# A change to a kernel

A Trainium2 kernel in raw Bass. Each change is traced through the code before it is run; then its result is given, and at the end why.

## The inputs

From the reference program:

~~~python
D_MODEL = 1024
BATCH = 1
SEQ = 512
DEPTH = 2
GRID_W = 64
CTX_LEN = 256
N_MIXERS = 2
N_GLA_LAYERS = (DEPTH + 1) // 2
N_MLA_LAYERS = DEPTH // 2
EPS = 1e-6
GLA_HEADS = 4
GLA_DK = D_MODEL // 2 // GLA_HEADS
GLA_DV = D_MODEL // GLA_HEADS
GLA_GATE_RANK = 16
GLA_GATE_NORMALIZER = 16.0
GLA_CHUNK = 64
GLA_IN = 2 * GLA_HEADS * GLA_DK + 2 * GLA_HEADS * GLA_DV
MLA_HEADS = 8
MLA_NOPE = 128
MLA_ROPE = 64
MLA_QK = MLA_NOPE + MLA_ROPE
MLA_V = 128
MLA_Q_RANK = 384
MLA_KV_RANK = 256
MLA_DOWN = MLA_Q_RANK + MLA_KV_RANK + MLA_ROPE
ROPE_THETA = 10000.0
ROPE_FREQS = MLA_ROPE // 4
Q_BLOCK = 128
D_FF = 2816
CONV_W = 3
HEAD_DIM = 64
SWA_Q_HEADS = 8
SWA_KV_HEADS = 2
WINDOW = 128
BLOCK = 128
DIFF_HEADS = 4
DIFF_QK_DIM = 64
DIFF_V_DIM = 2 * DIFF_QK_DIM
D_FF_2 = ((8 * D_MODEL // 3 + 127) // 128) * 128
CONV_WIDTH = 3
NEG = -1e30
SWA_Q = SWA_Q_HEADS * HEAD_DIM
SWA_KV = SWA_KV_HEADS * HEAD_DIM
DIFF_Q = DIFF_HEADS * 2 * DIFF_QK_DIM
DIFF_V = DIFF_HEADS * DIFF_V_DIM
def setup_inputs(seed=0):
    out = dict(first_inputs(seed))
    for name, value in second_inputs(seed + 1).items():
        if name != "x":
            out[name + "_2"] = value
    return out
def setup_inputs(seed=0):
    import zlib
    import numpy as np
    out = dict(_drawn_inputs(seed))
    spreads = {}
    factors = {'gla_gate_b': 4.126,
     'gla_out_norm': 4.358,
     'mla_q_lora_norm': 8.0,
     'mla_kv_lora_norm': 3.168,
     'mla_q_norm': 8.0,
     'mla_k_norm': 8.0,
     'ffn_conv_b': 3.029,
     'qn_a_2': 8.0,
     'kn_a_2': 8.0,
     'sink_2': 8.0,
     'qn_b_2': 5.516,
     'kn_b_2': 5.922,
     'lk2_2': 4.175,
     'subln_2': 3.916,
     'g_ffn_2': 3.25,
     'conv_b_2': 4.673}
    for name, (base, spread) in spreads.items():
        noise = np.random.default_rng([zlib.crc32(name.encode()), seed]).standard_normal(out[name].shape)
        drawn = base * np.exp(spread * noise) if base else spread * noise
        out[name] = __import__('jax').numpy.asarray(drawn.astype(out[name].dtype))
    for name, factor in factors.items():
        out[name] = (out[name] * factor).astype(out[name].dtype)
    return out
~~~

## The kernel

This version passes the check below. Parts that the changes do not touch are left out, as marked.

~~~python
from contextlib import ExitStack
import numpy as np
import concourse.bass as bass
from concourse import mybir
F32 = mybir.dt.float32
F32R = mybir.dt.float32r
I32 = mybir.dt.int32
ALU = mybir.AluOpType
ACT = mybir.ActivationFunctionType
AX = mybir.AxisListType
P = 128
D = 1024
DT = D // P
NX, NC_ = 512, 256
NT = NX + NC_
SEG_X, SEG_C = (0, NX), (NX, NT)
# ... lines 17 to 22 stand in the diff
FH = FT // 2
CHUNK = 64
GH = 4
# ... lines 26 to 29 left out
ARENA = 32768
# ... lines 31 to 34 left out
FFN_T = (33, 135)
PACKED = ((0, 25), (93, 136), (195, 229), (289, 323))
LN_EXP_SET = 6
# ... lines 38 to 77 left out
def wait(eng, point):
    if point is not None:
        eng.wait_ge(*point)
class Counts:
    def __init__(self, sems):
        self.sems, self.n, self.passed = sems, {k: 0 for k in sems}, []
    def at(self, name, lag=0, on=None):
        v = self.n[name] - lag
        return (self.sems[on or name], v) if v > 0 else None
    def next(self, name, by=1):
        self.n[name] += by
        return self.at(name)
    def out(self, name, by=1):
        self.n[name] += by
        self.passed = [*self.passed[-1:], self.at(name)]
        return self.sems[name], by
# ... lines 94 to 110 left out
    for half in range(2):
# ... lines 112 to 130 left out
        for part in range(2):
# ... lines 132 to 205 left out
    def normed(dst, gain, dmas=1):
        return dict(kind="norm", k=8, dmas=dmas, segs=ONLY_X, half=True, dim=64, gain=gain, dst=dst, rope=dst)
    def turned(dst, pitch):
        return dict(kind="turn", k=8, dmas=1, segs=ONLY_X, dst=dst, pitch=pitch)
# ... lines 210 to 215 left out
def build(nc, A, out):
    ctx = ExitStack()
    with ctx:
# ... lines 219 to 224 left out
        AR = sb("arena_r", [P, ARENA], F32R)
        WL = sb("w_lo", [P, RING], F32R)
        WH = sb("w_hi", [P, RING], F32R)
        X = sb("X", [P, DT, NT])
        T = sb("temps", [P, 6, NT])
        SQSUM = sb("square_sum", [P, NT])
        CF = sb("fixed_constants", [P, C_FIX])
        CP = sb("phase_constants", [P, PC])
        MOD = sb("modulation", [P, 2 * 48 * 2])
        GAIN = sb("norm_gains", [P, 64])
        CS = sb("silu_c", [P, 2 * DT + 30])
        ADA_IN = sb("modulation_weights", [P, 1024])
        ST = sb("row_stats", [P, 64])
# ... lines 238 to 245 left out
        def v_(name, i=0, n=1):
            return VT[:, col[name] + i:col[name] + i + n]
# ... lines 248 to 250 left out
        START = [0]
# ... lines 252 to 263 left out
        PS = ctx.enter_context(nc.psum_tensor("psum", [P, 8, 512], F32))
        PSF = PS[:, :, :].rearrange("p b n -> p (b n)")
        HALF = NT // 2
        def seg_n(s):
            return s[1] - s[0]
        def pair(q):
            return PSF[:, q * 1024 + 128:q * 1024 + 128 + NT]
        def flat(q):
            return PSF[:, q * 1024:q * 1024 + NT]
        def pieces(segs):
            if segs is SHIFTED:
                return ((0, HALF), (HALF, HALF + 2))
            if segs is SHIFTED_X:
                return ((0, NX // 2), (NX // 2, NX // 2 + 2))
            return ((0, HALF), (HALF, HALF)) if segs is ALL else ((0, NX),)
# ... lines 279 to 284 stand in the diff
            if segs is ALL:
                return pair((t + upper) % slots)
            if slots == 4:
                return PS[:, upper + t % 4, :]
            return PS[:, (upper + 2 * (t - upper)) % 4, :] if upper else PS[:, 2 * (t % 2), :]
        def raw(t):
# ... lines 291 to 297 left out
        def r_(start, size):
            return AR[:, start:start + size]
        def hi_of(nt):
            return lambda k, a=0, n=None: r_(k * nt + a, n or nt)
        def lo_of(nt):
            return lambda k, a=0, n=None: r_(8 * nt + k * nt + a, n or nt)
# ... lines 304 to 309 left out
        MIX_BLOCKS, FFN_BLOCKS, FFN_LEAD = 32, 48, 4
        C_ROWS, MIX0 = (28672, 29216), 24576
        def ada_block(b):
            if b < MIX_BLOCKS:
                return f_(MIX0 + b % 4 * 1024, 1024)
# ... lines 315 to 327 stand in the diff
        def halves(ap):
            return ap.rearrange("p (a b) -> p a b", a=2)
        RS = X[:, 0:2, NX:NT]
        SCALED = [ADA_IN[:, 0:NX], ADA_IN[:, NX:2 * NX]]
        QA0, KA0, VA0, QB0, KB0, VB0, PT2, E2 = 8192, 10240, 10752, 11264, 13312, 15360, 17408, 19456
        names = """setup_dma x_in0 x_in1 x_in2 x_in3 x_in4 x_in5 x_in6 x_in7 pc_dma w_in0 w_in1 w_in2 w_in3 w_in4 w_in5 ada_in0 ada_in1 ada_in2 ada_in3 ada_in4 ada_in5 ada_in6 ada_in7 rows_in rows_silu block_in0 block_in1 block_in2 block_in3 late_in0 late_in1 out_dma w2_dma
            vt_in ready act_own dve_own w_hi w_lo lin_done free_a free_v
# ... lines 335 to 341 stand in the diff
        def conv_col(kind, l, tap, part, half, i):
            if kind == 1:
                return v_("conv_w", l * 132 + tap * 44 + part * FT + half * FH + i)
# ... lines 345 to 376 left out
        LATENTS = ((3, NX, LC0, 384, CNQ0), (2, NT, LC0 + 3 * NX, 256, CN0), (1, NT, LC0 + 3 * NX + 2 * NT, 64, None))
        E1 = [T[:, 2 + n, :] for n in range(4)]
        KV_ROOT, KPE_ROOT, KPE_SQ = (f_(a, NT) for a in (6144, 9216, 8448))
# ... lines 380 to 394 left out
        BAND = 9
        def band_step(n):
# ... lines 397 to 405 stand in the diff
        @block.sync
        def _(sp):
            C = Counts(sems)
            def load(t):
                if FREED[t] > 0:
                    sp.wait_ge(sems["lin_done"], FREED[t])
                src = weights[START[t]:START[t + 1]].rearrange("(p n) -> p n", p=P)
                sp.dma_start(raw(t), src).then_inc(*C.out(f"w_in{t % N_IN}", 16))
            sp.dma_start(VT[:, :], A["vectors"]).then_inc(*C.out("vt_in", 16))
            xt = A["xt"].rearrange("p (k n) -> p k n", n=NT)
            for k in range(DT):
                sp.dma_start(X[:, k, :], xt[:, k, :]).then_inc(*C.out(f"x_in{k}", 16))
# ... lines 418 to 451 left out
                    sp.wait_ge(sems["rope_made"], MLA_ROPES)
# ... lines 453 to 459 left out
        def _(pool):
            C = Counts(sems)
            pool.dma_start(CF[:, :], const[:, 0:C_FIX]).then_inc(*C.out("setup_dma", 16))
            def swap_rows(to, dst, landed):
                for row in range(2):
                    pool.dma_start(to[row:P:2, :], AF[1 - row:P:2, dst:dst + NX]).then_inc(*C.out(landed, 16))
            def swap(dst, made, turned):
                pool.wait_ge(sems["tail_made"], made)
                if turned >= 2:
                    pool.wait_ge(sems["rope_made"], turned)
                swap_rows(ROTATED[turned % 2], dst, f"rot_in{turned % 2}")
            pool.wait_ge(sems["kpe_made"], 1)
# ... lines 472 to 482 left out
        @block.tensor
        def _(pe):
# ... lines 485 to 496 stand in the diff
                    if ready is not None:
                        pe.wait_ge(*ready(k))
                    c = slice(k * P, (k + 1) * P)
                    for t in tiles:
                        if inside is not None and k == 0:
                            pe.wait_ge(sems["w_lo"], t + 1)
                        for a, (w, x) in enumerate(((w_hi(t), hi), (w_hi(t), lo), (w_lo(t), hi))):
                            for s, m in pieces(segs):
                                last = mm(lin_at(t, segs, slots, upper)[:, s:s + m], w[:, c], x(k, s, m),
# ... lines 506 to 511 stand in the diff
                        between(k)
            def progress(name, n):
                base = C.n[name]
                C.n[name] += n
                return lambda k: (sems[name], base + k + 1)
            def norm_sum(segs, at=None):
                dst = at if at is not None else pair(C.n["lin_done"] % 4) if segs is ALL else PS[:, 4, :]
                pe.wait_ge(*C.next("sq_added", 6))
                for s, n in pieces(segs):
                    mm(dst[:, s:s + n], ones, SQSUM[:, s:s + n], start=True, stop=False)
                pe.wait_ge(*C.next("res_sq", 8))
                for s, n in pieces(segs):
                    last = mm(dst[:, s:s + n], ones, T[:, 5, s:s + n], start=False, stop=True)
                last.then_inc(*C.out("sum_done"))
# ... lines 526 to 607 left out
                def at(d, t):
                    return PS[:, d, t * P:(t + 1) * P] if t < 4 else PS[:, 2, d * 256 + (t - 4) * P:d * 256 + (t - 3) * P]
# ... lines 610 to 666 left out
            def residual(segs, hi, lo, ready=None, first=1, upper=0, between=None, inside=None):
                linear(first, segs, hi, lo, "free_v", 4, ready, between, upper, inside)
                for _ in range(first, 8):
                    linear(1, segs, hi, lo, "free_v", 4, upper=upper)
            pe.wait_ge(*C.at("o_taken"))
            residual(ALL, lambda k, a, n: r_(y_tile(k // 2, k % 2) + a, n), lambda k, a, n: r_(r_tile(k // 2, k % 2) + a, n),
                     yr, 2, 3, between=last_head)
            raw_hi = lambda k, a, n: r_(RAW0 + k * NX + a, n)
# ... lines 675 to 691 stand in the diff
                def __init__(self):
                    self.n = 0
                def stage2(self, spec, behind):
                    par = self.n % 2
                    self.n += 1
                    pe.wait_ge(*C.at("free_a", lag=behind))
                    wait(pe, C.at("tail_sum", lag=1, on="tail_made"))
# ... lines 699 to 707 left out
                    last.then_inc(*C.out("tail_sum"))
            def pipeline(specs, lin):
                tail = Tail()
                for n in range(len(specs) + 1):
                    if n < len(specs):
# ... lines 713 to 722 stand in the diff
                if m == 2:
                    pe.wait_ge(*C.next("kpe_squared"))
                    pe.wait_ge(sems["rs_made"], ROOTS_AHEAD + 1)
                else:
                    pe.wait_ge(*C.next("lat_sum"))
                segs = ONLY_X if m == 0 else ALL
                dst = PS[:, 4, :] if m == 0 else pair(2)
                src = KPE_SQ if m == 2 else SQSUM
                for s, n in pieces(segs):
                    last = mm(dst[:, s:s + n], blk if m == 2 else ones, src[:, s:s + n], start=True, stop=True)
                last.then_inc(*C.out("sum_done"))
# ... lines 734 to 753 left out
                    pe.wait_ge(sems["rs_made"], ROOTS_AHEAD + 2)
            pipeline(specs, lin)
            pe.wait_ge(*C.at("tail_sum", on="tail_made"))
            pe.wait_ge(sems["rope_made"], MLA_ROPES)
# ... lines 758 to 824 left out
                        pe.wait_ge(sems["tail_rs"], normed + sum(s["kind"] == "norm" for s in specs[:n + 1]))
                    else:
                        pe.wait_ge(sems["tail_made"], tails + n + 1)
# ... lines 828 to 843 left out
                        pe.wait_ge(sems["rope_made"], turns + 5)
                        pe.wait_ge(sems["tail_made"], tails + 6)
# ... lines 846 to 883 left out
                        pe.wait_ge(sems["rope_made"], turns + 10 + j)
# ... lines 885 to 982 left out
        def _(act):
            C = Counts(sems)
            eps = CF[:, C_LAM + 5:C_LAM + 6]
            def step(out_, in_, func, signal, after=None, **kw):
                wait(act, after or C.before_last())
                act.activation(out_, in_, func, **kw).then_inc(*C.out(signal))
            def load_set(which):
                act.add_instruction(mybir.InstLoadActFuncSet(name=nc.get_next_instruction_name(), act_func_set_id=which))
            def inverse_root(dst, src, dim, signal):
                step(dst, src, ACT.Ln, "act_own", scale=1.0 / dim, bias=eps)
                step(dst, dst, ACT.Exp, signal, after=C.at("act_own"), scale=-0.5)
            def split_to(last):
                while C.n["w_hi"] <= min(last, N_TILES - 1):
                    t = C.n["w_hi"]
                    act.wait_ge(sems[f"w_in{t % N_IN}"], 16 * (t // N_IN + 1))
                    step(w_hi(t), raw(t), ACT.Copy, "w_hi")
# ... lines 999 to 1005 left out
            def norm(segs, shift, dim=D, splits=((2, 2),)):
                t, nt = C.n["lin_done"], width(segs)
                load_set(LN_EXP_SET)
                act.wait_ge(*C.next("sum_done"))
                inverse_root(T[:, 2, 0:nt], pair(t % 4) if segs is ALL else PS[:, 4, :], dim, "rs_made")
                for after, n in splits:
                    if after < 0:
                        split_to(t + n)
                for k in range(DT):
                    act.wait_ge(*C.next("t_made"))
                    for s in segs:
                        step(r_(k * nt + s[0], seg_n(s)), T[:, (0, 1, 3)[k % 3], s[0]:s[1]], ACT.Identity,
                             "h_hi" if s is segs[-1] else "act_own", bias=shift(k, s))
# ... lines 1019 to 1053 stand in the diff
            def square(m, x, nt, added, ready):
                wait(act, ready)
                if m >= 3:
                    act.wait_ge(sems["sq_added"], added + m - 2)
                step(T[:, 4 + m % 2, 0:nt] if m else SQSUM[:, 0:nt], x, ACT.Square, "res_sq")
            def ffn_up(kind, l, half, segs):
                nt = width(segs)
                for i in range(FH):
                    raw = kind == 2
                    for part in range(2):
                        t = ahead()
# ... lines 1065 to 1075 stand in the diff
                    if kind == 1 or raw:
                        act.wait_ge(*C.next("prod_made"))
                    if kind == 2:
                        act.wait_ge(*C.next("free_v"))
# ... lines 1080 to 1086 stand in the diff
                for half in range(2):
                    ffn_up(kind, l, half, segs)
                    residual(segs, half == 1 and not last, gain if half == 1 else None)
# ... lines 1090 to 1098 left out
            def mod_shift(l, kind):
                base = l * 96 + (0 if kind == 0 else 24) * 2
                return lambda k, s: MOD[:, base + 2 * k + (0 if s is SEG_X else 1):base + 2 * k + (0 if s is SEG_X else 1) + 1]
# ... lines 1102 to 1170 left out
                    step(r_(y_tile(h, v), NT), GATED[v], ACT.Copy, "h_hi")
            def taken(h):
                act.wait_ge(*C.next("o_done"))
                for n in range(2):
                    step(T[:, 4 + n, :], PSF[:, n * NT:(n + 1) * NT], ACT.Copy, "o_taken")
            def normed(h):
# ... lines 1177 to 1182 left out
                for t in range(NTT):
                    step(normed_piece(t), normed_piece(t), ACT.Identity, "on_made", after=C.at("act_own") if t == 0 else None,
                         scale=ST[:, 8 + t:9 + t])
            keys_turned(0)
            for h in range(GH):
# ... lines 1188 to 1192 left out
                taken(h)
                if h + 1 < GH:
# ... lines 1195 to 1202 stand in the diff
                    if n < len(specs):
                        par, sp_ = n % 2, specs[n]
                        t = ahead()
                        act.wait_ge(*C.at("lin_done"))
                        wait(act, C.at("tail_sum", on="tail_made"))
                        src, nt = lin_at(t, sp_["segs"], slots), width(sp_["segs"])
# ... lines 1209 to 1213 left out
                    if n >= 1:
                        par, sp_ = (n - 1) % 2, specs[n - 1]
                        C.n["tail_sum"] += 1
                        if sp_["kind"] == "norm":
                            act.wait_ge(*C.at("tail_sum"))
                            nt = width(sp_["segs"])
                            src = pair(2 + par) if sp_["segs"] is ALL else PS[:, 4 + 2 * par, :]
# ... lines 1221 to 1265 left out
            def exps(n):
                b = n % 2
                act.wait_ge(*C.next("nm_made"))
                step(E1[n % 4], flat(2 + b), ACT.Exp, "e_made", scale=SC,
                     bias=ST[:, 16 * b + 1:16 * b + 2], accum_out=ST[:, 16 * b + 2:16 * b + 3])
# ... lines 1271 to 1276 left out
            for p in range(18):
                for s in (2 * p, 2 * p + 1):
                    if s < 32:
                        exps(s)
                    if 2 <= s < 34:
# ... lines 1282 to 1289 stand in the diff
                factor()
                act.wait_ge(*C.next("lam_sum"))
# ... lines 1292 to 1294 left out
                def squared(n):
                    act.wait_ge(*C.next("raw_scaled"))
                    if n >= 2:
                        act.wait_ge(sems["tail_sum"], summed + n - 1)
                    step(T[:, n % 2, 0:NX], T[:, 2 + n % 2, 0:NX], ACT.Square if specs[n]["kind"] == "norm" else ACT.Copy, "free_a")
                def tail_root(n):
                    if specs[n]["kind"] != "norm":
                        return
                    act.wait_ge(sems["tail_sum"], summed + n + 1)
                    if n >= 2:
                        act.wait_ge(sems["tail_made"], tails + n - 1)
# ... lines 1306 to 1357 left out
                def taken(j):
                    act.wait_ge(*C.next("pv_done"))
                    if j == 3:
                        step(T[:, 1, 0:NX], PS[:, 2, :], ACT.Square, "od_made")
                    step(T[:, 0, 0:NX], PS[:, 2, :], ACT.Copy, "act_own")
                    if j < 3:
                        step(T[:, 1, 0:NX], PS[:, 2, :], ACT.Square, "od_made")
                def rooted(j):
                    act.wait_ge(*C.next("sum_done"))
                    inverse_root(T[:, 2, 0:NX], PS[:, 0 if j == 3 else 2, :], P, "sub_rs")
                def outputs(j):
                    act.wait_ge(*C.next("t_made"))
# ... lines 1370 to 1381 left out
                    if n > 4 and n % 4 == 3:
                        outputs(n // 4 - 1)
# ... lines 1384 to 1391 stand in the diff
            def step(op, signal, *args, after=None, **kw):
                wait(dve, after or C.before_last())
                op(*args, **kw).then_inc(*C.out(signal))
            tt, stt, ts, cp = dve.tensor_tensor, dve.scalar_tensor_tensor, dve.tensor_scalar, dve.tensor_copy
            def split_to(last):
                while C.n["w_lo"] <= min(last, N_TILES - 1):
                    t = C.n["w_lo"]
                    dve.wait_ge(sems["w_hi"], t + 1)
                    step(tt, "w_lo", w_lo(t), raw(t), w_hi(t).bitcast(F32), ALU.subtract)
            def ahead():
                t = C.n["lin_done"]
# ... lines 1403 to 1440 stand in the diff
                    dve.wait_ge(*C.next("res_sq"))
                step(tt, "sq_added", SQSUM[:, 0:nt], SQSUM[:, 0:nt], T[:, 4 + m % 2, 0:nt], ALU.add, after=C.at("sq_added"))
            def modulation(b):
                rows, late = vector_rows(b), b >= MIX_BLOCKS
# ... lines 1445 to 1447 left out
                for s in (1, 0) if rows < 64 else (0,):
                    dst = ada_block(b) if s == 0 else scratch.rearrange("p a n -> p (a n)")[:, 0:1024]
                    step(dve.tensor_tensor_reduce, "dve_own" if s else "mod_made", dst, ada_block(b), f_(C_ROWS[late] + s * 1024, 1024),
                         1.0, v_("b_ada", rows), ALU.mult, ALU.add, MOD[:, 2 * rows + s:2 * rows + s + 1])
            def late_modulation(t):
# ... lines 1453 to 1465 stand in the diff
                    dve.wait_ge(*C.at("lin_done"))
                    for s in segs:
# ... lines 1468 to 1482 stand in the diff
                marks = []
                for s in segs:
# ... lines 1485 to 1493 left out
            def ffn_up(kind, l, half, segs):
                nt = width(segs)
                for i in range(FH):
                    raw = kind == 2
# ... lines 1498 to 1504 stand in the diff
                            step(tt, "raw_scaled", halves(src), halves(lin_at(t, segs, 4)), RS, ALU.mult)
                        if kind == 1 or part == 0:
                            dve.wait_ge(*C.next("u_made"))
                            conv(kind, l, half, i, part, segs, src)
                        else:
                            dve.wait_ge(*C.at("lin_done"))
# ... lines 1511 to 1517 left out
                    dve.wait_ge(*C.next("act_hi"))
                    step(tt, "act_ready", r_(ACT0 + FH * nt + i * nt, nt), T[:, 3, 0:nt], r_(ACT0 + i * nt, nt).bitcast(F32),
# ... lines 1520 to 1526 stand in the diff
                    ffn_up(kind, l, half, segs)
                    if half == 1 and segs is ALL:
                        gains(1, 0)
                        gains(1, 1)
                    residual(segs, gate, half == 1 and not last, 0, next_gain if half == 1 else None)
# ... lines 1532 to 1537 left out
            def rows(k):
# ... lines 1539 to 1558 left out
            def mod_gain(l, kd):
                def g(k, s):
                    a = ((l * 2 + kd) * 2 + (0 if s is SEG_X else 1)) * 8 + k
                    return GAIN[:, a:a + 1]
                return g
            def mod_col(l, tile):
                def g(m, s):
                    a = 2 * m + (l * 96 + 2 * tile + (0 if s is SEG_X else 1))
                    return MOD[:, a:a + 1]
                return g
# ... lines 1569 to 1619 left out
                step(tt, "dve_own", tile_decay(h), chunk[:, :, 0::2], chunk[:, :, 1::2], ALU.mult)
# ... lines 1621 to 1686 left out
                    step(tt, "h_done", r_(r_tile(h, v), NT), GATED[v], r_(y_tile(h, v), NT).bitcast(F32), ALU.subtract)
# ... lines 1688 to 1691 left out
            dve.wait_ge(sems["lin_done"], 25)
# ... lines 1693 to 1697 left out
            for h in range(GH):
# ... lines 1699 to 1714 left out
                    decayed(h + 1)
                if h:
# ... lines 1717 to 1724 stand in the diff
                step(tt, "dve_own", SQSUM[:, 0:NX], KPE_TURNED if key else ROTATED[r], CP[:, PC_SIN:PC_SIN + NX], ALU.mult)
                step(tt, "dve_own", f_(dst, NX), f_(dst, NX), CP[:, PC_COS:PC_COS + NX], ALU.mult)
                step(tt, "rope_made", f_(dst, NX), f_(dst, NX), SQSUM[:, 0:NX], ALU.add, after=C.at("dve_own"))
            def pipeline(specs, latents):
                for n in range(len(specs) + 1):
# ... lines 1730 to 1732 left out
                    if 1 <= n <= len(specs):
# ... lines 1734 to 1736 left out
                        if s_["kind"] == "norm":
                            dve.wait_ge(*C.next("tail_rs"))
                            step(stt, "tail_made", f_(s_["dst"], nt), T[:, 2 + par, 0:nt], v_(s_["gain"]), T[:, 4 + par, 0:nt],
                                 ALU.mult, ALU.mult)
                        else:
                            dve.wait_ge(*C.at("tail_sum"))
# ... lines 1743 to 1747 left out
            def taken(m):
                t = C.n["lin_done"] - 1
                src = lin_at(t, SHIFTED_X if m < 3 else SHIFTED, 2)
                dve.wait_ge(*C.at("lin_done"))
                step(cp, "dve_own", down_shift(m), src[:, NX:NX + 2])
                to = down_latent(m)
                step(tt, "down_taken" if m < 3 else "dve_own", halves(to[:, 0:NX]), halves(src[:, 0:NX]), DOWN_RS[:, 0:2], ALU.mult)
                if m >= 3:
                    step(tt, "down_taken", to[:, NX:NT], src[:, NX + 2:WIDE], DOWN_RS[:, 2], ALU.mult)
# ... lines 1757 to 1814 left out
            for p in range(18):
# ... lines 1816 to 1821 left out
                if p < 16:
                    probs(2 * p)
# ... lines 1824 to 1831 stand in the diff
            for l in range(2):
                for c in range(2):
                    step(tt, "lam_in" if c else "dve_own", ST[:, 32 + c:33 + c], v_(f"lq{c + 1}", l), v_(f"lk{c + 1}", l), ALU.mult)
                t0 = ahead()
                dve.wait_ge(*C.next("rs_made"))
# ... lines 1837 to 1869 left out
                    dve.wait_ge(sems["lin_done"], t0 + n + 1)
# ... lines 1871 to 1879 left out
                        dve.wait_ge(sems["tail_sum"], tails + n + 1)
# ... lines 1881 to 1933 left out
                for n in range(16):
# ... lines 1935 to 1940 left out
                    else:
                        dve.wait_ge(*C.at("lin_done"))
# ... lines 1943 to 1947 left out
                        low(n // 4 - 2)
                low(2)
# ... lines 1950 to 1957 stand in the diff
          "lq2_2 lk2_2 subln_2 w_out_2 g_ffn_2 w_up_2 conv_w_2 conv_b_2 w_down_2").split()
def kernel(**inputs):
# ... lines 1960 to 1971 left out
~~~

## The check

Each version is built for the chip and then run in the instruction-level simulator with its race detector on. The run must end, and the outputs must be finite and agree with the reference within bounds. A version can fail by a data race, a semaphore race, a deadlock, NaN or inf, wrong values, a read of memory that it has not written, or a refusal by the build. The simulator fills memory that was never written with NaN and refuses most reads of bytes that still belong to an earlier tile.

## Change 1, to the kernel above

~~~diff
--- before.py
+++ after.py
@@ -17,6 +17,7 @@
 ALL, ONLY_X = (SEG_X, SEG_C), (SEG_X,)
 WIDE = NT + 2
 SHIFTED, SHIFTED_X = ((0, WIDE),), ((0, NX + 2),)
+FIRST_RAW = 3
 EPS = 1e-6
 FF = 2816
 FT = FF // P
@@ -279,6 +280,8 @@
         def width(segs):
             return NT if segs is ALL else NX
         def lin_at(t, segs, slots, upper=0):
+            if segs in (SHIFTED, SHIFTED_X) and slots == 4:
+                return raw_tile(ALL if segs is SHIFTED else ONLY_X, t - FFN_T[segs is SHIFTED_X])
             if segs is SHIFTED or segs is SHIFTED_X:
                 a = t % slots * 1024 + (128 if segs is SHIFTED else 256)
                 return PSF[:, a:a + segs[0][1]]
@@ -315,13 +318,35 @@
             return ADA_IN[:, :] if b % 2 else f_(C_ROWS[1] + 2048, 1024)
         V0, W0, QK0, R0, W2_0, Z1_0 = 18432, 0, 12288, 24576, 30720, 31744
         ACT0 = 12320
-        def down_row(k, lo, s=None):
-            a = (8 * lo + k) * WIDE
-            if s is None:
-                return AR[:, a:a + WIDE]
-            return r_(a, NX) if s is SEG_X else r_(a + NX + 2, NT - NX)
-        def down_shifts(lo):
-            return AR[:, 8 * lo * WIDE:8 * (lo + 1) * WIDE].rearrange("p (k n) -> p k n", n=WIDE)[:, :, NX:NX + 2]
+        def raw_rows(at, c_at, shift_at, mod, gain):
+            return dict(part=lambda k, lo, s: r_(at(k, lo) + (0 if s is SEG_X else c_at), seg_n(s)),
+                        row=lambda k, lo: lambda a, n: r_(at(k, lo) + a, n),
+                        shift=lambda k, lo: r_(at(k, lo) + shift_at, 2),
+                        mod=lambda k: MOD[:, mod + 2 * k:mod + 2 * k + 2],
+                        gain=lambda k, s: GAIN[:, (2 * gain + (s is SEG_C)) * 8 + k:(2 * gain + (s is SEG_C)) * 8 + k + 1])
+        RAW1 = 23616
+        DOWN_ROWS = raw_rows(lambda k, lo: (8 * lo + k) * WIDE, NX + 2, NX, 96, 2)
+        UP_ROWS = {ALL: raw_rows(lambda k, lo: 18432 + (2 * k + lo) * WIDE if k < 3 else (8 * lo + k) * WIDE, NX, NT, 48, 1),
+                   ONLY_X: raw_rows(lambda k, lo: RAW1 + (8 * lo + k) * (NX + 2), None, NX, 144, 3)}
+        def later_rows(gain):
+            return dict(part=lambda k, lo, s: r_(RAW0 + 8 * lo * NX + k * NX, NX), shift=None, gain=lambda k, s: gain(k))
+        def raw_of(rows, lo):
+            return lambda k, a, n: rows["row"](k, lo)(a, n)
+        def wide_of(lo):
+            return lambda k, a=0, n=NT: r_((8 * lo + k) * WIDE + a, n)
+        def raw_sum(segs):
+            return pair(0) if segs is ALL else PS[:, 7, :]
+        def raw_tile(segs, j):
+            if segs is ALL:
+                a = (FFN_T[0] + j) % 4 * 1024 + 128
+                return PSF[:, a:a + WIDE]
+            return PSF[:, j * 1024 + 256:j * 1024 + 258 + NX]
+        def raw_taken_to(segs, j):
+            return (T[:, 4], T[:, 5], SQSUM)[j][:, 0:width(segs)]
+        def raw_shift(j):
+            return ST[:, 48 + 2 * j:50 + 2 * j]
+        def up_at(t, segs):
+            return lin_at(t, segs, 4, 4 if segs is ONLY_X and t < FFN_T[1] + 60 else 0)
         CN0, LC0, QN0, QR0, MK0, MV0, KPE0, PT0 = 3072, 12320, 12288, 10240, 16384, 22528, 28672, 29440
         CNQ0 = PT0
         RAW0 = 24576
@@ -335,7 +360,7 @@
             tr_done cs_made ada_done ada_turned rows_made mod_made res_sq sq_added sum_done rs_made t_made h_hi h_done
             vt_done z_shared z_done z_taken l_made b_made exps_made ends_made ks_made lk_made qk_made q2_made kt_done kt_made sc_done mt_made
             state_done upd o_done o_taken sq_made on_made ot_done gated u_made silu_made prod_made act_hi act_ready
-            tail_sum tail_rs tail_made rot_in0 rot_in1 kpe_in rope_made down_taken shift_hi lat_sq lat_sum kpe_squared cn_done kpe_made
+            tail_sum tail_rs tail_made rot_in0 rot_in1 kpe_in rope_made down_taken up_taken row_used lat_sq lat_sum kpe_squared cn_done kpe_made
             nm_made e_made p_made tp_done pt_made pv_done y_hi y_done od_made
             lam_in lam_sum lam_exp sub_rs zero_made raw_hi raw_done raw_scaled dve_gate""".split()
         sems = {n: ctx.enter_context(nc.semaphore(n)) for n in names}
@@ -397,9 +422,6 @@
             return 2 * (n - BAND) if BAND <= n < 18 else None
         def window(q):
             return max(0, q - 1), min(3, q + 1) - max(0, q - 1) + 1
-        def down_gain(k, s):
-            a = (2 * 2 + (0 if s is SEG_X else 1)) * 8 + k
-            return GAIN[:, a:a + 1]
         block = ctx.enter_context(nc.Block())
         const, weights = A["const"], A["weights"]
         NFIX = [C_FIX + i * PC for i in range(4)]
@@ -485,12 +507,12 @@
             C = Counts(sems)
             ident, ones, blk = CF[:, C_ID:C_ID + P], CF[:, C_ONE:C_ONE + P], CF[:, C_BLK:C_BLK + P]
             mm = pe.matmul
-            def linear(n, segs, hi, lo, free, slots, ready=None, between=None, upper=0, inside=None):
+            def linear(n, segs, hi, lo, free, slots, ready=None, between=None, upper=0, inside=None, freed=None, used=None):
                 tiles = range(C.n["lin_done"], C.n["lin_done"] + n)
                 for t in tiles:
                     if inside is None:
                         pe.wait_ge(sems["w_lo"], t + 1)
-                    wait(pe, C.at(free, lag=slots - 1))
+                    wait(pe, C.at(free, lag=slots - 1) if freed is None else freed or None)
                     C.n[free] += 1
                 n_k = ROWS[tiles[0]]
                 for k in range(n_k):
@@ -506,6 +528,8 @@
                                           start=(k == 0 and a == 0), stop=(k == n_k - 1 and a == 2))
                         if k == n_k - 1:
                             last.then_inc(*C.out("lin_done"))
+                        elif used is not None and k >= 3:
+                            last.then_inc(*C.out(used))
                         if inside is not None:
                             inside(k, t)
                     if between is not None:
@@ -675,17 +699,26 @@
             raw_lo = lambda k, a, n: r_(RAW0 + 8 * NX + k * NX + a, n)
             def ffn(segs, raw=False):
                 nt = width(segs)
-                hi, lo = (raw_hi, raw_lo) if raw else (hi_of(nt), lo_of(nt))
+                hi, lo = (raw_hi, raw_lo) if raw else (wide_of(0), wide_of(1)) if segs is ALL else (hi_of(nt), lo_of(nt))
                 a_hi = lambda k, a, n: r_(ACT0 + k * nt + a, n)
                 a_lo = lambda k, a, n: r_(ACT0 + FH * nt + k * nt + a, n)
+                upper = 4 if segs is ONLY_X and not raw else 0
                 if raw:
                     linear(1, segs, hi, lo, "free_v", 4, progress("raw_done", 8), between=lambda k: norm_sum(segs) if k == 6 else None)
                 else:
-                    norm_sum(segs)
-                    linear(2, segs, hi, lo, "free_v", 4, progress("h_done", 8))
+                    shifted, rows = SHIFTED if segs is ALL else SHIFTED_X, UP_ROWS[segs]
+                    linear(1, shifted, raw_of(rows, 0), raw_of(rows, 1), "free_v", 4, progress("raw_done", 8),
+                           between=lambda k: norm_sum(segs, raw_sum(segs)) if k == 6 else None)
+                    linear(1, shifted, raw_of(rows, 0), raw_of(rows, 1), "free_v", 4)
+                    linear(1, shifted, raw_of(rows, 0), raw_of(rows, 1), "free_v", 4, used="row_used" if segs is ALL else None)
+                    base = C.n["up_taken"]
+                    C.n["up_taken"] += FIRST_RAW
+                    for n, count in enumerate((0, 1, 2, 3) if segs is ALL else (0, 0, 3, 3)):
+                        freed = (sems["up_taken"], base + count) if count else ()
+                        linear(1, segs, hi, lo, "free_v", 4, progress("h_done", 8) if n == 0 else None, upper=upper, freed=freed)
                 for half in range(2):
-                    for m in range((1 if raw else 2) * (half == 0), 2 * FH):
-                        linear(1, segs, hi, lo, "free_v", 4)
+                    for m in range((1 if raw else FIRST_RAW + 4) * (half == 0), 2 * FH):
+                        linear(1, segs, hi, lo, "free_v", 4, upper=upper)
                     residual(segs, a_hi, a_lo, progress("act_ready", FH))
             ffn(ALL)
             class Tail:
@@ -713,10 +746,7 @@
                         lin(n, specs[n])
                     if n >= 1:
                         tail.stage2(specs[n - 1], int(n < len(specs)))
-            def wide_hi(k, a, n):
-                return down_row(k, 0)[:, a:a + n]
-            def wide_lo(k, a, n):
-                return down_row(k, 1)[:, a:a + n]
+            wide_hi, wide_lo = raw_of(DOWN_ROWS, 0), raw_of(DOWN_ROWS, 1)
             linear(1, SHIFTED_X, wide_hi, wide_lo, "down_taken", 2, progress("raw_done", 8),
                    between=lambda k: norm_sum(ALL, pair(2)) if k == 6 else None)
             def latent_sum(m):
@@ -1019,35 +1049,52 @@
                     for after, n in splits:
                         if after == k:
                             split_to(t + n)
+            def up_norm(segs, shift):
+                t, nt = C.n["lin_done"], width(segs)
+                load_set(LN_EXP_SET)
+                split_to(t + 2)
+                act.wait_ge(*C.next("sum_done"))
+                inverse_root(T[:, 2, 0:nt], raw_sum(segs), D, "rs_made")
+                for k in range(DT):
+                    act.wait_ge(*C.next("t_made"))
+                    if segs is ALL and k >= 3:
+                        if k < 7:
+                            act.wait_ge(*C.next("row_used"))
+                        else:
+                            act.wait_ge(sems["lin_done"], t + FIRST_RAW)
+                    for s in segs:
+                        to = wide_of(0)(k, s[0], seg_n(s)) if segs is ALL else hi_of(NX)(k, s[0], seg_n(s))
+                        step(to, T[:, (0, 1, 3)[k % 3], s[0]:s[1]], ACT.Identity,
+                             "h_hi" if s is segs[-1] else "act_own", bias=shift(k, s))
+                    if k in (2, 7):
+                        split_to(t + (3 if k == 2 else 4))
             def factor():
                 load_set(LN_EXP_SET)
                 act.wait_ge(*C.next("sum_done"))
                 inverse_root(RS, halves(PS[:, 4, :]), D, "rs_made")
-            def raw_high(m, segs, gain):
-                if segs is ONLY_X:
-                    step(r_(RAW0 + m * NX, NX), X[:, m, 0:NX], ACT.Identity, "raw_hi", scale=gain(m), bias=v_("zero"))
-                    return
-                for s in ALL:
-                    step(down_row(m, 0, s), X[:, m, s[0]:s[1]], ACT.Identity, "raw_hi" if s is SEG_C else "act_own", scale=gain(m, s), bias=v_("zero"))
-                if m == 0:
-                    step(down_shifts(0), MOD[:, 96:112].rearrange("p (k s) -> p k s", s=2), ACT.Copy, "shift_hi")
-            def residual(segs, squares, gain=None):
+            def raw_high(m, segs, rows):
+                for s in segs:
+                    step(rows["part"](m, 0, s), X[:, m, s[0]:s[1]], ACT.Identity,
+                         "act_own" if rows["shift"] or s is not segs[-1] else "raw_hi", scale=rows["gain"](m, s), bias=v_("zero"))
+                if rows["shift"]:
+                    step(rows["shift"](m, 0), rows["mod"](m), ACT.Copy, "raw_hi")
+            def residual(segs, squares, rows=None):
                 nt, added = width(segs), C.n["sq_added"]
                 for m in range(8):
-                    rows_first = gain is not None and m == 7
-                    if rows_first:
+                    last_rows = rows is not None and m == 7
+                    if last_rows:
                         C.n["lin_done"] += 1
                     else:
                         ahead()
                     C.n["free_v"] += 1
-                    if rows_first:
+                    if last_rows:
                         wait(act, C.at("free_v"))
-                        raw_high(m, segs, gain)
+                        raw_high(m, segs, rows)
                     if squares:
                         square(m, X[:, m, 0:nt], nt, added, C.at("free_v"))
-                    if gain is not None and not rows_first:
-                        raw_high(m, segs, gain)
-                    if rows_first:
+                    if rows is not None and not last_rows:
+                        raw_high(m, segs, rows)
+                    if last_rows:
                         split_to(C.n["lin_done"] + 1)
                 if squares:
                     C.n["sq_added"] += 6
@@ -1065,11 +1112,20 @@
                         if t == FFN_T[0] + 3:
                             silu_rows(1)
                         if kind == 1 or part == 0:
+                            src = SCALED[i % 2] if raw else up_at(t, segs)
                             if raw:
                                 act.wait_ge(*C.next("raw_scaled"))
+                            elif half == 0 and 2 * i + part < FIRST_RAW:
+                                src = raw_taken_to(segs, 2 * i + part)
+                                act.wait_ge(*C.next("up_taken"))
+                                for s in segs:
+                                    of = raw_shift(2 * i + part)
+                                    step(src[:, s[0]:s[1]], src[:, s[0]:s[1]], ACT.Identity, "act_own",
+                                         bias=of[:, 1:2] if s is SEG_C else of[:, 0:1])
                             else:
                                 act.wait_ge(*C.at("lin_done"))
-                            step(T[:, part, 0:nt], SCALED[i % 2] if raw else lin_at(t, segs, 4), ACT.Identity, "u_made",
+                            step(T[:, part, 0:nt], src, ACT.Identity, "u_made",
+                                 after=C.at("act_own") if half == 0 and 2 * i + part < FIRST_RAW and kind == 1 else None,
                                  scale=conv_col(kind, l, 1, part, half, i), bias=bias_col(kind, l, part, half, i))
                     act.wait_ge(*C.next("free_v", 2 if kind == 1 else 1))
                     step(T[:, 2, 0:nt], T[:, 1 if kind == 1 else 0, 0:nt], ACT.Silu, "silu_made")
@@ -1080,7 +1136,7 @@
                     step(r_(ACT0 + i * nt, nt), T[:, 3, 0:nt], ACT.Copy, "act_hi")
             def ffn(kind, l, segs, shift, last=False, gain=None):
                 if kind == 1:
-                    norm(segs, shift)
+                    up_norm(segs, shift)
                 else:
                     factor()
                 load_set(SILU_SET)
@@ -1195,8 +1251,8 @@
                     keys_turned(h + 1)
                 normed(h)
             high(GH - 1)
-            residual(ALL, True)
-            ffn(1, 0, ALL, mod_shift(0, 1), gain=down_gain)
+            residual(ALL, True, UP_ROWS[ALL])
+            ffn(1, 0, ALL, mod_shift(0, 1), gain=DOWN_ROWS)
             def pipeline(specs, slots, latents):
                 for n in range(len(specs) + 1):
                     latents(n)
@@ -1282,8 +1338,8 @@
                         turned(s - 2)
                     if p > 4 and p % 4 == 1:
                         outputs(2 * (p // 4 - 1) + s % 2)
-            residual(ONLY_X, True)
-            ffn(1, 1, ONLY_X, mod_shift(1, 1), gain=lambda m: v_("g_attn", m))
+            residual(ONLY_X, True, UP_ROWS[ONLY_X])
+            ffn(1, 1, ONLY_X, mod_shift(1, 1), gain=later_rows(lambda m: v_("g_attn", m)))
             specs = second_specs(QA0, KA0, VA0, QB0, KB0, VB0)
             SC = 0.125
             for l in range(2):
@@ -1384,8 +1440,8 @@
                 taken(3)
                 rooted(3)
                 outputs(3)
-                residual(ONLY_X, True, lambda m: v_("g_ffn", l * 8 + m))
-                ffn(2, l, ONLY_X, None, last=l == 1, gain=None if l else lambda m: v_("g_attn", 8 + m))
+                residual(ONLY_X, True, later_rows(lambda m: v_("g_ffn", l * 8 + m)))
+                ffn(2, l, ONLY_X, None, last=l == 1, gain=None if l else later_rows(lambda m: v_("g_attn", 8 + m)))
         @block.vector
         def _(dve):
             C = Counts(sems)
@@ -1403,38 +1459,43 @@
                 C.n["lin_done"] += 1
                 split_to(t + 2)
                 return t
-            def norm(segs, gain, shift):
+            def up_norm(segs, gain, shift):
                 t, nt = C.n["lin_done"], width(segs)
                 wait(dve, C.at("dve_own"))
+                split_to(t + 2)
                 dve.wait_ge(*C.next("rs_made"))
                 def scaled(k):
                     for s in segs:
                         step(stt, "t_made" if s is segs[-1] else "dve_own", T[:, (0, 1, 3)[k % 3], s[0]:s[1]], X[:, k, s[0]:s[1]],
                              gain(k, s), T[:, 2, s[0]:s[1]], ALU.mult, ALU.mult)
+                def taken(j):
+                    src = raw_tile(segs, j)
+                    dve.wait_ge(sems["lin_done"], t + j + 1)
+                    step(cp, "dve_own", raw_shift(j), src[:, nt:nt + 2])
+                    step(tt, "up_taken", halves(raw_taken_to(segs, j)), halves(src[:, 0:nt]), halves(T[:, 2, 0:nt]), ALU.mult)
                 scaled(0)
                 for k in range(DT):
                     if k + 1 < DT:
                         scaled(k + 1)
                     dve.wait_ge(*C.next("h_hi"))
                     for s in segs:
-                        step(stt, "h_done" if s is segs[-1] else "dve_own", r_(8 * nt + k * nt + s[0], seg_n(s)),
-                             T[:, (0, 1, 3)[k % 3], s[0]:s[1]], shift(k, s), r_(k * nt + s[0], seg_n(s)).bitcast(F32),
-                             ALU.add, ALU.subtract)
+                        hi, lo = [wide_of(n)(k, s[0], seg_n(s)) if segs is ALL else (hi_of, lo_of)[n](NX)(k, s[0], seg_n(s)) for n in range(2)]
+                        step(stt, "h_done" if s is segs[-1] else "dve_own", lo,
+                             T[:, (0, 1, 3)[k % 3], s[0]:s[1]], shift(k, s), hi.bitcast(F32), ALU.add, ALU.subtract)
+                    if k == 2:
+                        taken(0)
+                        split_to(t + 3)
                     if k == 3:
-                        split_to(t + 2)
-            def raw_low(m, gain, segs=ONLY_X):
+                        taken(1)
+                taken(2)
+                split_to(t + 4)
+            def raw_low(m, rows, segs):
                 dve.wait_ge(*C.next("raw_hi"))
-                if segs is ALL:
-                    if m == 0:
-                        dve.wait_ge(*C.next("shift_hi"))
-                        step(tt, "dve_own", down_shifts(1), MOD[:, 96:112].rearrange("p (k s) -> p k s", s=2), down_shifts(0).bitcast(F32),
-                             ALU.subtract)
-                    for s in ALL:
-                        step(stt, "raw_done" if s is SEG_C else "dve_own", down_row(m, 1, s), X[:, m, s[0]:s[1]], gain(m, s),
-                             down_row(m, 0, s).bitcast(F32), ALU.mult, ALU.subtract)
-                    return
-                step(stt, "raw_done", r_(RAW0 + 8 * NX + m * NX, NX), X[:, m, 0:NX], gain(m), r_(RAW0 + m * NX, NX).bitcast(F32),
-                     ALU.mult, ALU.subtract)
+                for s in segs:
+                    step(stt, "dve_own" if rows["shift"] or s is not segs[-1] else "raw_done", rows["part"](m, 1, s), X[:, m, s[0]:s[1]],
+                         rows["gain"](m, s), rows["part"](m, 0, s).bitcast(F32), ALU.mult, ALU.subtract)
+                if rows["shift"]:
+                    step(tt, "raw_done", rows["shift"](m, 1), rows["mod"](m), rows["shift"](m, 0).bitcast(F32), ALU.subtract)
             def add_square(m, nt):
                 dve.wait_ge(*C.next("res_sq"))
                 if m == 1:
@@ -1453,13 +1514,13 @@
                 b = t - FFN_T[0] - FFN_LEAD
                 if 0 <= b < FFN_BLOCKS:
                     modulation(MIX_BLOCKS + b)
-            def residual(segs, gate, squares, upper=0, gain=None):
+            def residual(segs, gate, squares, upper=0, rows=None):
                 nt = width(segs)
                 for m in range(8):
                     late_modulation(C.n["lin_done"])
-                    rows_first = gain is not None and m == 7
+                    last_rows = rows is not None and m == 7
                     t = C.n["lin_done"]
-                    if rows_first:
+                    if last_rows:
                         C.n["lin_done"] += 1
                     else:
                         ahead()
@@ -1468,15 +1529,15 @@
                         x = X[:, m, s[0]:s[1]]
                         step(stt, "free_v" if s is segs[-1] else "dve_own", x, lin_at(t, segs, 4, upper)[:, s[0]:s[1]], gate(m, s), x,
                              ALU.mult, ALU.add)
-                    if rows_first:
-                        raw_low(6, gain, segs)
-                        raw_low(7, gain, segs)
+                    if last_rows:
+                        raw_low(6, rows, segs)
+                        raw_low(7, rows, segs)
                     if squares and m >= 2:
                         add_square(m - 1, nt)
-                    if rows_first:
+                    if last_rows:
                         split_to(t + 2)
-                    elif gain is not None and m:
-                        raw_low(m - 1, gain, segs)
+                    elif rows is not None and m:
+                        raw_low(m - 1, rows, segs)
                 if squares:
                     C.n["res_sq"] += 1
             def conv(kind, l, half, i, part, segs, src):
@@ -1498,7 +1559,8 @@
                     for part in range(2):
                         late_modulation(C.n["lin_done"])
                         t = ahead()
-                        src = lin_at(t, segs, 4)
+                        first_raw = kind == 1 and half == 0 and 2 * i + part < FIRST_RAW
+                        src = raw_taken_to(segs, 2 * i + part) if first_raw else up_at(t, segs)
                         if raw and part == 0:
                             dve.wait_ge(*C.at("lin_done"))
                             src = SCALED[i % 2]
@@ -1520,7 +1582,7 @@
                          ALU.subtract)
             def ffn(kind, l, segs, gain, shift, gate, last=False, next_gain=None):
                 if kind == 1:
-                    norm(segs, gain, shift)
+                    up_norm(segs, gain, shift)
                 else:
                     dve.wait_ge(*C.next("rs_made"))
                 for half in range(2):
@@ -1717,8 +1779,8 @@
                     low(h - 1)
             gated(GH - 1)
             low(GH - 1)
-            residual(ALL, mod_col(0, 16), True, 3)
-            ffn(1, 0, ALL, mod_gain(0, 1), mod_col(0, 24), mod_col(0, 40), next_gain=down_gain)
+            residual(ALL, mod_col(0, 16), True, 3, UP_ROWS[ALL])
+            ffn(1, 0, ALL, mod_gain(0, 1), mod_col(0, 24), mod_col(0, 40), next_gain=DOWN_ROWS)
             def rotate(dst, key=False):
                 r = (C.n["rope_made"] - 1) % 2
                 dve.wait_ge(*C.next("kpe_in" if key else f"rot_in{r}", 32))
@@ -1824,8 +1886,8 @@
                     probs(2 * p + 1)
                 if ended is not None:
                     low(ended + 1)
-            residual(ONLY_X, mod_col(1, 16), True, 4)
-            ffn(1, 1, ONLY_X, mod_gain(1, 1), mod_col(1, 24), mod_col(1, 40), next_gain=lambda m: v_("g_attn", m))
+            residual(ONLY_X, mod_col(1, 16), True, 4, UP_ROWS[ONLY_X])
+            ffn(1, 1, ONLY_X, mod_gain(1, 1), mod_col(1, 24), mod_col(1, 40), next_gain=later_rows(lambda m: v_("g_attn", m)))
             specs = second_specs(QA0, KA0, VA0, QB0, KB0, VB0)
             one = lambda m, s: G1S[:, 0:1]
             dve.wait_ge(*C.next("pc_dma", 16))
@@ -1950,8 +2012,8 @@
                 split_to(C.n["lin_done"] + 2)
                 scaled_out()
                 low(3)
-                residual(ONLY_X, one, True, 4, lambda m: v_("g_ffn", l * 8 + m))
-                ffn(2, l, ONLY_X, None, None, one, last=l == 1, next_gain=None if l else lambda m: v_("g_attn", 8 + m))
+                residual(ONLY_X, one, True, 4, later_rows(lambda m: v_("g_ffn", l * 8 + m)))
+                ffn(2, l, ONLY_X, None, None, one, last=l == 1, next_gain=None if l else later_rows(lambda m: v_("g_attn", 8 + m)))
 INPUTS = ("x c ctx c_ctx w_ada b_ada norm_mix norm_ffn gla_w_in gla_gate_w1 gla_gate_w2 gla_gate_b gla_out_norm "
           "gla_w_out mla_w_down mla_q_lora_norm mla_kv_lora_norm mla_w_uq mla_w_ukv mla_q_norm mla_k_norm mla_w_out "
           "ffn_w_up ffn_conv_w ffn_conv_b ffn_w_down g_attn_2 w_in_2 qn_a_2 kn_a_2 sink_2 qn_b_2 kn_b_2 lq1_2 lk1_2 "
~~~

### Trace

1. Hunks in order.
- Adds `FIRST_RAW = 3`.
- `lin_at` sends shifted four-slot tiles to `raw_tile`.
- `down_row`/`down_shifts` give way to `raw_rows`, `DOWN_ROWS`, `UP_ROWS`, `wide_of`, `raw_sum`, `raw_tile`, `raw_taken_to` (T4, T5, SQSUM), `raw_shift` (ST 48..53) and `up_at`.
- `shift_hi` becomes `up_taken` and `row_used`. `down_gain` goes.
- PE `linear` gains `freed` and `used`. PE `ffn` starts with three raw tiles and then four normed tiles.
- PE `wide_hi`/`wide_lo` come from `raw_of`.
- ACT gets `up_norm`, a new `raw_high`, `residual(rows)`, and raw sources in `ffn_up`.
- DVE gets `up_norm` with `taken`, a new `raw_low`, `residual(rows)` and `first_raw`.
- The call sites pass row tables.

2. Do raw tiles hit live PSUM, for ALL? `raw_tile` gives j=0,1,2 the quarters 33%4=1, 2 and 3, at offset 128, width 770. The pieces 384 and 386 keep each matmul inside one bank. The preceding residual has `upper` 3, so tiles 29, 30, 31, 32 sit in quarters 0, 1, 2, 3. At t=33 `C.at(free, lag=slots - 1)` covers only tile 29, while tile 30 shares quarter 1. The other wait is `pe.wait_ge(sems["w_lo"], t + 1)`, value 34. DVE makes that split in `ahead()` for tile 31, after tile 30's `free_v` operation and several chained operations. For t=34, w_lo 35 comes from `split_to(t + 2)` after tile 32's update. Tile 35 needs 36, made at the head of DVE `up_norm`. The overlap is therefore ordered, provided no left-out line splits farther ahead.

3. Sum and normed tiles, ALL. `raw_sum` is pair(0), where tile 29 is already freed. Tile 36 also lands in pair(0), with `freed=()`. Its first matmul waits h_done 1, which follows rs_made, so the root has been read. Tiles 37, 38, 39 use quarters 1, 2, 3 after up_taken 1, 2, 3. No conflict appears.

4. ONLY_X banks. Raw tiles 135..137 take banks 0-1, 2-3, 4-5. Residual tiles 131..134 are in banks 7, 4, 5, 6. At t=137 lag 3 reaches tile 133, so banks 4 and 5 are free. The sum in bank 7 needs tile 131, waited at t=135. Tiles 138..141 with `upper` 4 take banks 6, 7, 4, 5, and the last two wait for up_taken 3. Tile 139 in bank 7 follows h_done, hence the root read. This closes too.

5. Arena rows, ALL. Raw rows 0..2 lie at 18432..23052. Raw rows 3..7 lie at 2310..6160 and 8470..12320. Normed rows 0..2 go to 0..2308 and 6160..8468, disjoint from raw. Normed row 3 overwrites raw row 3, but ACT waits `row_used` first. PE increments that for k=3,4,5,6 of tile 35, four times, and ACT takes four. For k=7 it waits lin_done 36. The low rows follow h_hi. Activation rows from 12320 overlap 18432.., but both engines have by then seen lin_done 36. For ONLY_X, raw rows are 23616..31840, normed rows 0..8192, activations 12320..23584, all disjoint. Where the residual's own inputs lie is left out.

6. Could PE, ACT and DVE wait in a circle? ACT k=3 needs row_used 1, so tile 35 at k=3. That tile needs w_lo 36 and free_v through tile 31, both earlier than rs_made on DVE. DVE `taken(0)` and `taken(1)` need tiles 33 and 34, which need no h_done. No cycle.

7. Weight ring. ACT `split_to(t + 3)` at k=2 has no lin_done wait of its own, though tile 33 may be in its last row. It waits `w_in`, whose load waits `sems["lin_done"], FREED[t]`. The printed load suggests that covers the slot; ring sizes are left out, so nothing is claimed against it.

8. New values. MOD bases 48 and 144 and gain groups 1 and 3 match `mod_shift` and `mod_gain`; DOWN keeps 96 and 2. The `taken` multiply has one PSUM input. T[:,2] is read by `taken(2)` before any `free_v` from the conv, and ACT rewrites T[:,2] only after two of those. T4, T5 and SQSUM are written after rs_made, hence after the sum matmuls.

9. ACT's first use of T[:,0] in `ffn_up`. Before the change, ACT waited `lin_done` of tile 33. That tile consumed all eight h_done rows, so every DVE read of T0, T1 and T3 was over. Now tile 0 takes the branch `act.wait_ge(*C.next("up_taken"))`, value 1, reached at DVE k=2. Does something else order it? DVE k=6 runs `scaled(7)` (t_made 8), waits h_hi 7, then reads T[:, (0,1,3)[0]] = T0 for h_done 7. ACT after h_hi 7 waits t_made 8 and lin_done 36, writes h_hi 8, splits, loads the table, waits up_taken 1, edits T4, then writes T[:,0] as `u_made`. t_made 8 precedes the T0 read, and lin_done 36 belongs to a raw tile needing no h_done. ACT never waits h_done.

10. Part 1 is the same and tighter. ACT waits up_taken 2, issued at DVE k=3, and writes T[:,1]. DVE's k=7 low step reads T[:, (0,1,3)[1]] = T1 and starts only after h_hi 8. Nothing printed orders that read before ACT's write. Only `up_taken` 3, waited at i=1, would follow it, and so would the `free_v` wait, but both come after the T0 and T1 writes. `after=C.at("act_own")` concerns ACT alone.

11. Could a hidden wait close it? The split for t+4 needs tile 37's load; by the split pattern that depends on a tile before 36, not on a normed tile. ONLY_X has the same gap: at its first two parts the waits are up_taken 1 and 2. The Trainium skill's architecture overview says engines run in parallel and synchronise only through semaphores; long copies and a table load between them create no order.

12. Weighing. Banks, rows and counts hold by their waits. The open place is the lost lin_done wait, which also protected T0 and T1 from overwriting while DVE still reads them. In time the read probably ends first, so values would stay right, but the accesses are unordered on every schedule. The forecast is a data race on the temps buffer in the first FFN, unless the unseen `ahead` waits.

Verdict before the run: it fails with a data race (chance of passing: 24 in 100).

### Result

The version failed with a data race.

~~~text
RaceCondition: Single-core race (core 0)
WRITE(temps) without proper synchronization with prior op READ(temps) which is DVE instruction #461, but this WRITE is only synchronized with DVE instructions through #460.
Prior Instruction I-21886 : DVE TensorScalarPtr wait:S[dve_own]>=137 out=[dt.float32r@arena_r_set+10780:[[32768, 128], [1, 512]]] in=[dt.float32@temps_set:[[4608, 128], [1, 512]], dt.float32@modulation_set+60:[[192, 128], [1, 1]], dt.float32@arena_r_set+4620:[[32768, 128], [1, 512]]] op0=AluOpType.add reverse0=False op1=AluOpType.subtract reverse1=False apply_transpose=False is_tensor_scalar_addr=False is_scalar_tensor_tensor=True is_tensor_tensor_scan=False negate_second_output=False  update:S[dve_own]++1
Current Instruction I-16890 : ACT Activation wait:S[act_own]>=60 out=[dt.float32@temps_set:[[4608, 128], [1, 768]]] in=[dt.float32@temps_set+3072:[[4608, 128], [1, 768]], dt.float32@vectors_set+421:[[752, 128], [1, 1]], dt.float32@vectors_set+201:[[752, 128], [1, 1]], 0] func=ActivationFunctionType.Identity  update:S[u_made]++1
~~~

## Trying a fix

Step 9 found this: DVE #461 is the k=6 low step (output 10780 = 14 * 770, hi row 4620), reading T0, which ACT's `u_made` write overwrites after only `up_taken` 1; step 10 adds T1. ACT must first wait for `up_taken` 3, issued after every low step.

~~~diff
--- before.py
+++ after.py
@@ -1118,5 +1118,6 @@
                             elif half == 0 and 2 * i + part < FIRST_RAW:
                                 src = raw_taken_to(segs, 2 * i + part)
-                                act.wait_ge(*C.next("up_taken"))
+                                if i == 0 and part == 0:
+                                    act.wait_ge(*C.next("up_taken", FIRST_RAW))
                                 for s in segs:
                                     of = raw_shift(2 * i + part)
~~~

`taken(2)` stands after the whole low loop, so its `up_taken` orders all DVE reads of T0, T1 and T3 before ACT's first writes, in both FFNs. The total stays three per FFN. No circle arises: `taken(2)` needs raw tile 2, whose weights and rows are ready earlier, and stands behind low steps and a split whose `h_hi` and `w_hi` ACT gives in `up_norm`, before this wait. The remaining risk is a later fault in the ONLY_X rows or banks, where left-out layouts decide. Chance of passing: 80 in 100.

The patched version read memory that it had not written, or went out of bounds.

~~~text
RuntimeError: Attempt to read data for sbuf tensor modulation (id: 16) accessed memory that's partially uninitialized
~~~

### A second try, on top of the first

The race of the first try no longer shows; an uninitialised read does, which that race had likely hidden. The message names `modulation` but gives no instruction or column. DVE `modulation` writes `MOD[:, 2 * rows + s...]` for s 1 and 0 only if rows < 64, otherwise for s 0 alone. The change's `UP_ROWS[ONLY_X]` has base 144, so rows 72 to 79, and `mod` takes two adjacent columns: 145, 147 up to 159 were never written. ACT `raw_high` and DVE `raw_low` both read them. Bases 96 and 48 give rows 48 to 55 and 24 to 31, below 64. A repair has to fill both shift columns from written values; a step of 2 takes the SEG_X columns of rows k and k+1, and the second is never used for ONLY_X.

~~~diff
--- before.py
+++ after.py
@@ -323,5 +323,5 @@
                         row=lambda k, lo: lambda a, n: r_(at(k, lo) + a, n),
                         shift=lambda k, lo: r_(at(k, lo) + shift_at, 2),
-                        mod=lambda k: MOD[:, mod + 2 * k:mod + 2 * k + 2],
+                        mod=lambda k: MOD[:, mod + 2 * k:mod + 2 * k + 2] if c_at is not None else MOD[:, mod + 2 * k:mod + 2 * k + 4:2],
                         gain=lambda k, s: GAIN[:, (2 * gain + (s is SEG_C)) * 8 + k:(2 * gain + (s is SEG_C)) * 8 + k + 1])
         RAW1 = 23616
~~~

For ONLY_X the read becomes columns 144 + 2k and 146 + 2k, at most 160, row 80. Its SEG_X value likely belongs to the late blocks, which end at tile 84, well before tile 127. The bias uses only the first column, so values keep their meaning, and the shift keeps two columns. ALL and DOWN rows are unchanged. What remains is a later fault in ONLY_X arena rows, PSUM or ST columns, not reached before. Chance of passing: 80 in 100.

The patched version passed the check.

The run confirms both edits together; the race edit had already removed the race alone, while the `mod` edit was not run alone, nor was the patched version run on a chip. The first edit supplies the missing order. The second makes the access read only written columns; the values it puts in the second shift column for ONLY_X are still meaningless, and no later bias uses them, so for that fault the edit satisfies the check and leaves the used results as they were. Part 0 now also waits for `taken(1)` and `taken(2)`, so ACT's edit of T4 can no longer overlap them or DVE's last low steps. That column 160 is written by then was a guess at left-out lines, which the passing run bears out.

## Why change 1 failed

Before the change, ACT's `ffn_up` waited for the `lin_done` of a normed tile, which implied that PE had passed all eight `h_done` rows, so DVE had finished reading the T buffers. The new wait is for `up_taken` 1, which DVE signals at `k == 2`, before its low steps 3 to 7, so it implies nothing of the kind. The rule comes from the message, and the Trainium skill's architecture overview agrees: engines synchronise only through semaphores. The missing order is therefore real on a chip. Whether data would be lost is unclear, because ACT still does a last row, splits and a table load first (not run).

The run of the first try adds a rule of the check: in an ACT or DVE read like these of `MOD`, every element that the access takes must have been written before it, even one whose result is never used. The conditional loop over `s` leaves the second column of the later rows out.

The trace in hindsight. The forecast was right. Steps 9 and 10 decided it, and step 9 gives the reported pair exactly. The result settles step 12's doubt about the unseen ACT `ahead`: it supplies no covering wait. Step 8 checked only the bases, "MOD bases 48 and 144", not which of the columns taken from them are written, and so missed the second fault that the first run of the patch showed. Steps 2, 7 and 11 leaned on left-out lines; the patched version passed with them as they are.

To carry over. When a consumer's wait moves from a late semaphore to an earlier one, list every buffer the old wait also protected and find what orders each now, whether a new wait or one already there. Check too that a widened read covers only columns that have been written by then.
